# Normalised three-group multi-head attention with gated heads and residual output projection

A Trainium2 kernel in raw Bass, and a series of changes to it. Each change is traced through the code, then its result is given.

`plan` builds one list of steps, `PLAN`, and the engines walk it in order, each issuing its own part of a step. PE projects pair j + 1 in units of one `k` of one token tile into `psP` while it computes scores, transposes and value products for pair j; ACT copies finished tiles into `raw`, and Pool, ACT and DVE turn `raw` into normalised queries and keys, values and gates. The main matrix products use a high part and a low remainder held in float32r buffers. Counting semaphores order the work, and many awaited values come from the positions of steps in `PLAN` through `TURN0`, `VGATE` and `NORM`, or from the chunk counts in `CHUNK0`. At the end the mixed heads are transposed, multiplied by `w_out` and added to `x`.

## The inputs

The reference program's inputs, by name, type and shape:

~~~text
x: float32 [1, 1024, 1024]
norm_g: float32 [1, 1024]
w_in: float32 [1, 1024, 6152]
b_forget: float32 [1, 8]
q_norm_ch: float32 [1, 64]
k_norm_ch: float32 [1, 64]
q_norm_fox: float32 [1, 64]
k_norm_fox: float32 [1, 64]
rel_bias: float32 [1, 8, 257]
w_out: float32 [1, 1536, 1024]
~~~

## The kernel

This version passes the check below. Parts that the changes do not touch are left out, as marked.

~~~python
from contextlib import ExitStack
import numpy as np
import concourse.bass as bass
from concourse import mybir
F32 = mybir.dt.float32
F32R = mybir.dt.float32r
ALU = mybir.AluOpType
ACT = mybir.ActivationFunctionType
AX = mybir.AxisListType
P = 128
SEQ = 1024
DM = 1024
HD = 64
HG = 8
WG = HG * HD
NGROUP = 3
DMIX = NGROUP * WG
RELW = 257
CHUNK = 64
WIN = 5
EPS = 1e-6
BIG_NEG = -1e30
KT = DM // P
TT = SEQ // P
MT = DMIX // P
PAIRS = NGROUP * HG // 2
PPG = HG // 2
NB = PAIRS * 2 * TT
HALF = 512
RING = 3
REVW = P * WIN + P
def group(n):
    return n // (2 * TT * PPG)
def slot(n):
    return (n // TT) % 2
def window(n):
    b = n % TT
    return (max(0, b - WIN + 1), min(b + 1, WIN)) if group(n) == 1 else (0, b + 1)
def score_parts(n):
    k0, nb = window(n)
    w = nb * P
    if w <= HALF:
        return 0, [(0, k0 * P, max(w, 256))]
    off = 256 if w == 640 else 0
    return off, [(off, k0 * P, HALF - off), (HALF, k0 * P + HALF - off, w + off - HALF)]
def chunks(n):
    nb = window(n)[1]
    return [(c, min(4, nb - c)) for c in range(0, nb, 4)]
CHUNK0 = [0]
for _n in range(NB):
    CHUNK0.append(CHUNK0[-1] + len(chunks(_n)))
def extras(j, r):
    found = []
    if r == 0:
        if j:
            found.append([("norm", j, 1)])
        if j + 1 < PAIRS:
            found.append([("weights", j + 1, KT - 2), ("weights", j + 1, KT - 1)])
    if r == 1:
        found += [[("heads", j, 0, 1)], [("vgate", j, 0, 1), ("vgate", j, 1, 0)]]
    if r == 3:
        found.append([("heads", j, 1, 0)])
    if r == 4:
        found.append([("vgate", j, 1, 1)])
    if r == 5:
        found.append([("heads", j, 1, 1)])
    if j + 1 < PAIRS:
        if r in (9, 15) and j + 1 >= PPG:
            found.append([("stats", j + 1, r // 15)])
        if r == 10:
            found.append([("norm", j + 1, 0)])
        if r == 11:
            found += [[("heads", j + 1, 0, 0)], [("vgate", j + 1, 0, 0)]]
    if 13 <= r and j + 2 < PAIRS:
        found.append([("weights", j + 2, k) for k in (2 * (r - 13), 2 * (r - 13) + 1)])
    if r < MT and j + 1 == PAIRS:
        found.append([("wout", 0, r)])
    return found
def plan():
    steps = [("square", 0), ("square", 1)]
    for t in range(TT):
        steps.append(("x", t))
        if t + 2 < TT:
            steps.append(("square", t + 2))
        if t < 4:
            steps += [("weights", 0, 2 * t), ("weights", 0, 2 * t + 1)]
        if t >= 4:
            steps += [("project", 0, t - 4, 0, KT), ("raw", 0, t - 4)]
    for t in range(4, TT):
        steps += [("project", 0, t, 0, KT), ("raw", 0, t)]
    steps += [("norm", 0, 0), ("norm", 0, 1), ("heads", 0, 0, 0), ("vgate", 0, 0, 0)]
    steps += [("weights", 1, k) for k in range(KT - 2)]
    steps.append(("forget", 0))
    for n in range(NB + 3):
        j, r = divmod(n, 2 * TT)
        items = []
        if n < NB:
            items.append([("scores", n)])
        if n >= 3:
            items.append([("fold", n - 3)])
        if 2 <= n < NB + 2:
            items.append([("values", n - 2)])
        if 1 <= n < NB + 1:
            items += [[("turn", n - 1, u)] for u in range(len(chunks(n - 1)))]
        if n < NB:
            items += extras(j, r)
        if r == 0:
            done = 0
        for i, item in enumerate(items):
            steps += item
            if n < NB and j + 1 < PAIRS:
                t, k = divmod(done, KT)
                k1 = min(KT, k + UNIT0[r] + (i + 1) * UNITS[r] // len(items) - done)
                if k1 > k:
                    steps += [("project", j + 1, t, k, k1)] + ([("raw", j + 1, t)] if k1 == KT else [])
                    done += k1 - k
    steps.append(("mixed", 0))
    for t in range(TT):
        if t + 1 < TT:
            steps.append(("mixed", t + 1))
        steps.append(("out", t))
    return steps
UNITS = [4, 4, 5, 5, 5, 4, 4, 3, 5, 5, 5, 4, 4, 4, 3, 0]
UNIT0 = [sum(UNITS[:r]) for r in range(2 * TT + 1)]
assert UNIT0[-1] == KT * TT
PLAN = plan()
def turns_of(step):
    if step[0] == "x":
        return 2
    if step[0] == "heads":
        return 1
    if step[0] == "turn":
        return 1
    if step[0] == "fold":
        return 1
    if step[0] == "mixed":
        return MT // 4
    return 0
TURN0, HI0 = {}, {}
_t = _h = 0
for _s in PLAN:
    TURN0[_s], HI0[_s] = _t, _h
    _t += turns_of(_s)
    _h += turns_of(_s) if _s[0] != "fold" else 0
VGATE = {s[1:]: i for i, s in enumerate(s for s in PLAN if s[0] == "vgate")}
NORM = {s[1:]: i for i, s in enumerate(s for s in PLAN if s[0] == "norm")}
NORM_A = 2 * PPG
def wchunk(step):
    if step[0] == "weights":
        return step[1] * KT + step[2]
    return PAIRS * KT + 2 * step[2]
def build(nc, x, norm_g, w_in, b_forget, q_norm_ch, k_norm_ch, q_norm_fox, k_norm_fox, rel_bias, w_out, out):
    decay_d = nc.dram_tensor("decay_scratch", (HG, SEQ), F32).ap()
    rev_d = nc.dram_tensor("bias_scratch", (HG, REVW), F32).ap()
    skew_d = nc.dram_tensor("skew_scratch", (HG, P, REVW), F32).ap()
    mix_d = nc.dram_tensor("mixed_scratch", (SEQ, DMIX), F32).ap()
    with ExitStack() as ctx:
        def sb(name, shape, dt=F32):
            return ctx.enter_context(nc.sbuf_tensor(name, shape, dt))
        def sem(name):
            return ctx.enter_context(nc.semaphore(name))
        big = sb("big", [P, 2 * MT * DM], F32R)
        hT = [big[:, i * KT * SEQ:(i + 1) * KT * SEQ].rearrange("p (k s) -> p k s", k=KT) for i in range(2)]
        w0 = 2 * KT * SEQ
        wpair = [big[:, w0 + i * KT * HALF:w0 + (i + 1) * KT * HALF].rearrange("p (k c) -> p k c", k=KT)
                 for i in range(2)]
        wo = [big[:, i * MT * DM:(i + 1) * MT * DM].rearrange("p (k c) -> p k c", k=MT) for i in range(2)]
        wraw = sb("wraw", [P, 3, HALF])
        raw = sb("raw", [P, TT, HALF])
        stack = sb("stack", [P, 2, 3, SEQ], F32R)
        vst = sb("vst", [P, 2, TT, P], F32R)
        qks = sb("qks", [P, 2, TT, 2, HD])
        gate = sb("gate", [P, 2, TT, HD])
        zbuf = sb("zbuf", [P, 2, SEQ])
        rbuf = sb("rbuf", [P, 2, SEQ + 1])
        bias = sb("bias", [P, 2, SEQ])
        pt = sb("pt", [P, RING, 4, 2, P], F32R)
        mo = sb("mo", [P, 2, TT, HD])
        ident = sb("ident", [P, P])
        identr = sb("identr", [P, P], F32R)
        foldm = sb("foldm", [P, HD])
        mask = sb("mask", [P, 386], F32R)
        ocopy = sb("ocopy", [P, P])
        osum = sb("osum", [P, 2, P])
        gain = sb("gain", [P, NGROUP])
        small = sb("small", [P, 4, 4])
        xs = sb("xs", [P, 2, 2])
        ms = sb("ms", [P, 32])
        rs = sb("rs", [P, 32])
        mhalf = sb("mhalf", [P, 32])
        bf = sb("bf", [HG, 1])
        psS = ctx.enter_context(nc.psum_tensor("psS", [P, 2, 2 * HALF], F32))
        psT = ctx.enter_context(nc.psum_tensor("psT", [P, 2, HALF], F32))
        psO = ctx.enter_context(nc.psum_tensor("psO", [P, HALF], F32))
        psP = ctx.enter_context(nc.psum_tensor("psP", [P, HALF], F32))
        mixin = raw[:, :, :].rearrange("p a b -> p (a b)")
        mixT = [[stack[:, i, :, :].rearrange("p a b -> p (a b)")[:, q * DMIX:(q + 1) * DMIX] for q in range(2)]
                for i in range(2)]
# ... lines 199 to 212 left out
        s_wk = sem("s_wk")
        s_raw = sem("s_raw")
        s_sq = sem("s_sq")
        s_sum = sem("s_sum")
# ... lines 217 to 250 left out
        s_xr = [sem("s_xr0"), sem("s_xr1")]
        wf_raw = ocopy[:, 0:KT * HG].rearrange("p (k c) -> p k c", k=KT)
        wf_hl = [pt[:, 0, i, 0, 0:KT * HG].rearrange("p (k c) -> p k c", k=KT) for i in range(2)]
        f_rows = [bias[0:HG, 0, :], bias[0:HG, 1, :], rbuf[0:HG, 0, 0:SEQ], rbuf[0:HG, 1, 0:SEQ]]
        rel_row = osum[0:HG, :, :].rearrange("p a b -> p (a b)")
        rev_row = mo[0:HG, :, :, :].rearrange("p a b c -> p (a b c)")[:, 0:REVW]
        gx = bias[:, 1, :]
        xt = [raw[:, 2 * i:2 * i + 2, :].rearrange("p a b -> p (a b)") for i in range(4)]
        def by_head(w):
            return w.rearrange("p (h f c) -> p f h c", h=2, f=4)
        def part(f, s, u):
            return raw[:, 4 * u:4 * u + 4, (4 * s + f) * HD:(4 * s + f + 1) * HD]
        def nslot(n):
            a = 2 * TT * PPG
            return min(n, a), max(0, n - a)
        def last_turn(step):
            return TURN0[step] + turns_of(step)
        def turned(n):
            return last_turn(("turn", n, len(chunks(n)) - 1))
        def bias_loads(n):
            return n // (2 * TT) - PPG + 1
        block = ctx.enter_context(nc.Block())
        @block.sync
        def _(sp):
            def load_mixed(t):
                if t % 4 == 0:
                    sp.wait_ge(s_mo[t // 2], 16 * PAIRS)
                    sp.wait_ge(s_mo[t // 2 + 1], 16 * PAIRS)
                if t >= 2:
                    sp.wait_ge(s_turn, last_turn(("mixed", t - 2)))
                sp.dma_start(mixin[:, (t % 2) * DMIX:(t % 2 + 1) * DMIX],
                             mix_d[t * P:(t + 1) * P, :]).then_inc(s_mx[t % 2], 16)
                if t < 2:
                    sp.wait_ge(s_turn, turned(NB - 2 + t))
                else:
                    sp.wait_ge(s_res, t - 1)
                sp.dma_start(zbuf[:, t % 2, :], x[0, t * P:(t + 1) * P, :]).then_inc(s_xr[t % 2], 16)
            def load_weights(c):
                if c < PAIRS * KT:
                    j, k = divmod(c, KT)
                    g, jj = divmod(j, PPG)
                    src = w_in[0, k * P:(k + 1) * P, g * 4 * WG:(g + 1) * 4 * WG].rearrange(
                        "p (f c) -> p f c", f=4)[:, :, jj * P:(jj + 1) * P]
                    dst = wraw[:, c % 3, :].rearrange("p (f c) -> p f c", f=4)
                elif c < PAIRS * KT + 2 * MT:
                    k, i = divmod(c - PAIRS * KT, 2)
                    src = w_out[0, k * P:(k + 1) * P, i * HALF:(i + 1) * HALF]
                    dst = wraw[:, c % 3, :]
                else:
                    return
                if c >= 3:
# ... lines 302 to 316 left out
            for step in PLAN:
                if step[0] == "x" and step[1] + 4 < TT:
                    t = step[1] + 4
                    sp.wait_ge(s_turn, 2 * (t - 3))
# ... lines 321 to 330 left out
                if step[0] in ("weights", "wout"):
                    for i in range(1 if step[0] == "weights" else 2):
                        load_weights(wchunk(step) + i + 3)
                if step[0] == "heads" and step[1] >= PPG and step[3] == 0:
                    _, j, s, _ = step
                    if j == PPG and s == 0:
                        sp.wait_ge(s_skew, 16 * HG)
                        sp.wait_ge(s_scr, 32)
# ... lines 339 to 341 left out
                    if j // PPG == 1:
                        src = bass.AP(skew_d[head].tensor, head * P * REVW + P - 1, [[REVW - 1, P], [1, P * WIN]])
                        sp.dma_start(bias[:, s, 0:P * WIN], src).then_inc(s_bias[s], 16)
                    else:
                        sp.dma_start(bias[:, s, :], decay_d[head:head + 1, :].broadcast_to([P, SEQ])
                                     ).then_inc(s_bias[s], 16)
                if step[0] == "fold" and step[1] % 4 == 3:
                    n = step[1]
                    h, u = n // TT, n % TT // 4
                    sp.wait_ge(s_evac, last_turn(step))
                    sp.dma_start(mix_d[u * HALF:(u + 1) * HALF, h * HD:(h + 1) * HD].rearrange("(t p) c -> p t c", p=P),
                                 mo[:, slot(n), 4 * u:4 * u + 4, :]).then_inc(s_mo[2 * u + slot(n)], 16)
                    if n == NB - 5:
                        for t in range(2):
                            load_mixed(t)
# ... lines 357 to 365 left out
        def _(pool):
# ... lines 367 to 381 left out
            for step in PLAN:
# ... lines 383 to 387 left out
                if step[0] == "stats":
                    _, j, u = step
                    pool.wait_ge(s_ss, 2 * (j - PPG) + u + 1)
                    nc.gpsimd.tensor_tensor(rs[:, 16 * u:16 * u + 16], ms[:, 16 * u:16 * u + 16], mhalf[:, 0:16],
                                            ALU.pow).then_inc(s_rs, 1)
                if step[0] == "norm" and step[1] < PPG:
                    _, j, u = step
                    pool.wait_ge(s_raw, TT * j + 4 * u + 4)
                    if j:
                        pool.wait_ge(s_turn, last_turn(("heads", j - 1, 1, u)))
                    nc.gpsimd.tensor_copy(
                        qks[:, :, 4 * u:4 * u + 4, :, :].rearrange("p s t f c -> p t s (f c)"),
                        raw[:, 4 * u:4 * u + 4, :].rearrange("p t (s c) -> p t s c", s=2)[:, :, :, 0:P]).then_inc(s_qc, 1)
                    pool.wait_ge(s_qc, NORM[j, u] + 1)
                if step[0] == "vgate" and step[1] // PPG == 1 and step[3] == 0:
                    _, j, s, u = step
                    jj = j - PPG
# ... lines 405 to 410 left out
        def _(act):
            act.wait_ge(s_const, 9)
            nc.scalar.activation(identr[:, :], ident[:, :], ACT.Copy).then_inc(s_const, 1)
            nc.scalar.activation(mask[:, :], bias[:, 0, 0:386], ACT.Copy).then_inc(s_const, 1)
            for step in PLAN:
                kind = step[0]
                if kind == "square":
                    t = step[1]
                    act.wait_ge(s_x[t % 4], 16 * (t // 4 + 1))
                    if t:
                        act.wait_ge(s_xsq, t)
                    if t >= 2:
                        act.wait_ge(s_xn, t - 1)
                    nc.scalar.activation(rbuf[:, 0, 0:SEQ], xt[t % 4], ACT.Square,
                                         accum_out=xs[:, t % 2, 0:1]).then_inc(s_xsq, 1)
                if kind == "x":
                    t = step[1]
                    for u in range(2):
                        m = TURN0[step] + u
                        act.wait_ge(s_turn, m + 1)
                        nc.scalar.activation(hT[0][:, 4 * u:4 * u + 4, t * P:(t + 1) * P],
                                             psT[:, m % 2, :].rearrange("p (k q) -> p k q", k=4),
                                             ACT.Copy).then_inc(s_hi, 1)
                if kind == "forget":
                    act.wait_ge(s_wf, 16)
                    nc.scalar.activation(wf_hl[0], wf_raw, ACT.Copy).then_inc(s_fa, 1)
                    act.wait_ge(s_fd, 3)
                    nc.scalar.activation(f_rows[2], f_rows[1], ACT.Abs).then_inc(s_fa, 1)
                    act.wait_ge(s_fa, 2)
                    nc.scalar.activation(f_rows[2], f_rows[2], ACT.Exp, scale=-1.0).then_inc(s_fa, 1)
                    act.wait_ge(s_fa, 3)
                    nc.scalar.activation(f_rows[3], f_rows[2], ACT.Ln, bias=1.0).then_inc(s_fa, 1)
                if kind in ("weights", "wout"):
                    for i in range(1 if kind == "weights" else 2):
                        c = wchunk(step) + i
                        if kind == "weights":
                            dst = by_head(wpair[0][:, step[2], :])
                            src = wraw[:, c % 3, :].rearrange("p (f h c) -> p f h c", f=4, h=2)
                            if step[1]:
                                act.wait_ge(s_wk, KT * (step[1] - 1) + step[2] + 1)
                        else:
                            dst = wo[0][:, step[2], i * HALF:(i + 1) * HALF]
                            src = wraw[:, c % 3, :]
                            if step[2] == 0:
                                act.wait_ge(s_wk, KT * PAIRS)
                        act.wait_ge(s_wld[c % 3], 16 * (c // 3 + 1))
                        nc.scalar.activation(dst, src, ACT.Copy).then_inc(s_whi, 1)
                if kind == "raw":
                    _, j, t = step
                    i = j * TT + t
                    if t < TT - 1:
                        act.wait_ge(s_proj, j * (TT - 1) + t + 1)
                    else:
                        act.wait_ge(s_wk, KT * (j + 1))
                    if t % 4 == 0 and j:
                        act.wait_ge(s_vlo, VGATE[j - 1, 1, t // 4] + 1)
                        act.wait_ge(s_gate, VGATE[j - 1, 1, t // 4] + 1)
                        norms = NORM[j - 1, t // 4] + 1
                        if j <= PPG:
                            act.wait_ge(s_qc, norms)
                        else:
                            act.wait_ge(s_qn, norms - NORM_A)
                    if j == 0:
                        act.wait_ge(s_turn, 2 * (t // 2 + 5))
                    nc.scalar.activation(raw[:, t, :], psP[:, :], ACT.Copy).then_inc(s_raw, 1)
                if kind == "stats":
                    _, j, u = step
                    act.wait_ge(s_turn, last_turn(("heads", j - 1, 1, u)))
                    act.wait_ge(s_raw, TT * j + 4 * u + 4)
                    nc.scalar.activation(qks[:, :, 4 * u:4 * u + 4, :, :].rearrange("p s t f c -> p t s (f c)"),
                                         raw[:, 4 * u:4 * u + 4, :].rearrange("p t (s c) -> p t s c", s=2)[:, :, :, 0:P],
                                         ACT.Square).then_inc(s_sq, 1)
                if kind == "heads":
                    _, j, s, u = step
                    g = j // PPG
                    m = TURN0[step]
                    cols = slice(u * HALF, (u + 1) * HALF)
                    last = (j - 1) * 2 * TT + (s + 1) * TT
                    if j:
                        act.wait_ge(s_scores, last)
                    else:
                        act.wait_ge(s_fd, 1)
                    act.wait_ge(s_turn, m + 1)
                    nc.scalar.activation(stack[0:HD, s, 0, cols], psT[0:HD, m % 2, :], ACT.Copy,
                                         scale=gain[0:HD, g:g + 1])
                    nc.scalar.activation(stack[0:HD, s, 1, cols], psT[HD:P, m % 2, :], ACT.Copy,
                                         scale=gain[HD:P, g:g + 1])
                    nc.scalar.activation(stack[HD:P, s, 2, cols], psT[HD:P, m % 2, :], ACT.Copy,
                                         scale=gain[HD:P, g:g + 1]).then_inc(s_hi, 1)
                if kind == "vgate":
                    _, j, s, u = step
                    last = (j - 1) * 2 * TT + (s + 1) * TT
                    if j:
                        act.wait_ge(s_pv, CHUNK0[last])
                    nc.scalar.activation(vst[:, s, 4 * u:4 * u + 4, 0:HD], part(2, s, u), ACT.Copy).then_inc(s_vhi, 1)
                    if j:
                        act.wait_ge(s_evac, last_turn(("fold", last - TT + 4 * u + 3)))
                    nc.scalar.activation(gate[:, s, 4 * u:4 * u + 4, :], part(3, s, u), ACT.Tanh,
                                         scale=0.5).then_inc(s_ge, 1)
                if kind == "scores":
                    n = step[1]
                    off, _ = score_parts(n)
                    w = window(n)[1] * P
                    src = psS[:, n % 2, off:off + w]
                    q = n % 4
                    if group(n) == 0:
                        if n >= 2:
                            act.wait_ge(s_turn, turned(n - 2))
                        else:
                            act.wait_ge(s_fd, 4)
                        act.wait_ge(s_scores, n + 1)
                        nc.scalar.activation(zbuf[:, n % 2, 0:w], src, ACT.Sigmoid)
                        nc.scalar.activation(rbuf[:, n % 2, 0:w], src, ACT.Sigmoid, scale=-1.0).then_inc(s_sig, 1)
                    else:
                        act.wait_ge(s_nm, nslot(n)[1] + 1)
                        if n >= 4 + 2 * TT * PPG:
                            act.wait_ge(s_rd, nslot(n)[1] - 3)
                        nc.scalar.activation(zbuf[:, n % 2, 0:w], zbuf[:, n % 2, 0:w], ACT.Exp,
                                             bias=small[:, q, 1:2], accum_out=small[:, q, 2:3]).then_inc(s_exp, 1)
                if kind == "values":
                    n = step[1]
                    act.wait_ge(s_pv, CHUNK0[n + 1])
                    nc.scalar.activation(ocopy[:, :], psO[:, 0:P], ACT.Copy).then_inc(s_oc, 1)
                if kind == "turn":
                    _, n, u = step
                    nb = chunks(n)[u][1]
                    m = TURN0[step]
                    ci = CHUNK0[n] + u
                    if ci >= RING:
                        act.wait_ge(s_pv, ci - RING + 1)
                    act.wait_ge(s_turn, m + 1)
                    nc.scalar.activation(pt[:, ci % RING, 0:nb, 0, :],
                                         psT[:, m % 2, 0:nb * P].rearrange("p (b q) -> p b q", b=nb),
                                         ACT.Copy).then_inc(s_hi, 1)
                if kind == "mixed":
                    t = step[1]
                    if t == 0:
                        act.wait_ge(s_scores, NB)
                    if t >= 2:
                        act.wait_ge(s_oacc, t - 1)
# ... lines 551 to 556 left out
        def _(dve):
# ... lines 558 to 566 left out
            for step in PLAN:
# ... lines 568 to 596 left out
                if kind in ("weights", "wout"):
                    for i in range(1 if kind == "weights" else 2):
                        c = wchunk(step) + i
                        if kind == "weights":
                            hi, lo = (by_head(w[:, step[2], :]) for w in wpair)
                            src = wraw[:, c % 3, :].rearrange("p (f h c) -> p f h c", f=4, h=2)
                        else:
                            hi, lo = (w[:, step[2], i * HALF:(i + 1) * HALF] for w in wo)
                            src = wraw[:, c % 3, :]
                        dve.wait_ge(s_whi, c + 1)
                        nc.vector.tensor_tensor(lo, src, hi.bitcast(F32), ALU.subtract).then_inc(s_wlo, 1)
                if kind == "stats":
# ... lines 609 to 617 left out
                    nc.vector.tensor_scalar(half, half, 1.0 / HD, EPS, ALU.mult, ALU.add).then_inc(s_ss, 1)
                if kind == "norm" and step[1] >= PPG:
                    _, j, u = step
                    dve.wait_ge(s_rs, TT + NORM[j, u] - NORM_A + 1)
# ... lines 622 to 626 left out
                    ins.then_inc(s_qn, 1)
                if kind == "heads":
                    _, j, s, u = step
                    g = j // PPG
# ... lines 631 to 642 left out
                    ).then_inc(s_evac, 1)
                if kind == "vgate":
                    _, j, s, u = step
                    i = VGATE[j, s, u]
# ... lines 647 to 653 left out
                if kind == "scores":
# ... lines 655 to 658 left out
                    if group(n) == 0:
# ... lines 660 to 666 left out
                        nc.vector.tensor_tensor(zbuf[:, n % 2, 0:w], zbuf[:, n % 2, 0:w],
                                                rbuf[:, n % 2, 1:w + 1], ALU.mult).then_inc(s_w, 1)
                    else:
                        i = nslot(n)[1]
                        if n % TT == 0:
# ... lines 672 to 676 left out
                        if i >= 4:
                            dve.wait_ge(s_exp, i - 3)
                        add = bias[:, slot(n), 0:w] if group(n) == 2 else bias[:, slot(n), P * WIN - w:P * WIN]
                        nc.vector.tensor_tensor_reduce(out=zbuf[:, n % 2, 0:w], in0=psS[:, n % 2, off:off + w],
                                                       in1=add, scale=1.0, scalar=-3.0e38, op0=ALU.add, op1=ALU.max,
# ... lines 682 to 701 left out
                if kind == "fold":
# ... lines 703 to 717 left out
                    if group(n):
                        nc.vector.scalar_tensor_tensor(out=mo[:, s, b, :], in0=src, scalar=small[:, n % 4, 3:4],
                                                       in1=gate[:, s, b, :], op0=ALU.mult,
                                                       op1=ALU.mult).then_inc(s_evac, 1)
                    else:
                        nc.vector.tensor_tensor(mo[:, s, b, :], src, gate[:, s, b, :], ALU.mult).then_inc(s_evac, 1)
                if kind == "mixed":
# ... lines 725 to 731 left out
                if kind == "out":
# ... lines 733 to 735 left out
                    if t < 2:
                        dve.wait_ge(s_w, 2 * TT * PPG)
                    else:
                        dve.wait_ge(s_out[t % 2], 16 * (t // 2))
                    nc.vector.tensor_tensor(rbuf[:, t % 2, 0:SEQ], psS[:, t % 2, :], zbuf[:, t % 2, :],
                                            ALU.add).then_inc(s_res, 1)
        @block.tensor
        def _(pe):
            pe.wait_ge(s_const, 11)
            for step in PLAN:
# ... lines 746 to 757 left out
                if kind == "forget":
                    pe.wait_ge(s_fd, 2)
                    pe.wait_ge(s_evac, 2 * TT)
                    for u in range(2):
                        for i, (a, b) in enumerate(((0, 0), (0, 1), (1, 0))):
                            for k in range(KT):
                                ins = nc.tensor.matmul(psS[0:HG, 0, u * HALF:(u + 1) * HALF], wf_hl[a][:, k, :],
                                                       hT[b][:, k, u * HALF:(u + 1) * HALF],
                                                       start=(i == 0 and k == 0), stop=(i == 2 and k == KT - 1))
                    ins.then_inc(s_f, 1)
                if kind == "project":
                    _, j, t, k0, k1 = step
                    i = j * TT + t
                    if i and k0 == 0:
                        pe.wait_ge(s_raw, i)
                    if j == 0 and k0 == 0:
                        pe.wait_ge(s_evac, last_turn(("x", t)))
                    for k in range(k0, k1):
                        if t == 0:
                            pe.wait_ge(s_wlo, KT * j + k + 1)
                        for q, (a, b) in enumerate(((0, 0), (0, 1), (1, 0))):
                            ins = nc.tensor.matmul(psP[:, :], hT[a][:, k, t * P:(t + 1) * P], wpair[b][:, k, :],
                                                   start=(k == 0 and q == 0), stop=(k == KT - 1 and q == 2))
                        if t == TT - 1:
                            ins.then_inc(s_wk, 1)
                    if k1 == KT and t < TT - 1:
                        ins.then_inc(s_proj, 1)
                if kind == "heads":
                    _, j, s, u = step
                    m = TURN0[step]
                    if j < PPG:
                        pe.wait_ge(s_qc, NORM[j, u] + 1)
                    else:
                        pe.wait_ge(s_qn, NORM[j, u] - NORM_A + 1)
                    pe.wait_ge(s_evac, m - 1)
# ... lines 793 to 797 left out
                if kind == "scores":
                    n = step[1]
                    s, b = slot(n), n % TT
                    if b % 4 == 0:
                        pe.wait_ge(s_evac, last_turn(("heads", n // (2 * TT), s, b // 4)))
                    if n >= 2:
                        a, bc = nslot(n - 1)
                        if group(n - 2):
                            pe.wait_ge(s_z, bc)
                        else:
                            pe.wait_ge(s_sig, a)
                    elif n == 0:
# ... lines 810 to 812 left out
                    for pi, (col, key, w) in enumerate(parts):
                        dst = psS[:, n % 2, col:col + w]
                        last = pi == len(parts) - 1
                        masked = group(n) != 1 and last
                        nc.tensor.matmul(dst, qs, stack[:, s, 1, key:key + w], start=True, stop=False)
                        ins = nc.tensor.matmul(dst, qs, stack[:, s, 2, key:key + w], start=False, stop=not masked)
                        if masked:
                            end = off + P * (b + 1) if b else 256
                            m0 = (1 if b else 1 + P) - (group(n) == 2)
                            ins = nc.tensor.matmul(psS[:, n % 2, end - 256:end], identr[:, :], mask[:, m0:m0 + 256],
                                                   start=False, stop=True)
# ... lines 824 to 840 left out
                if kind == "turn":
# ... lines 842 to 845 left out
                    if group(n):
                        pe.wait_ge(s_exp, bc)
                    else:
                        pe.wait_ge(s_w, a)
                    pe.wait_ge(s_evac, m - 1)
# ... lines 851 to 871 left out
                if kind == "out":
                    t = step[1]
                    pe.wait_ge(s_evac, last_turn(("mixed", t)))
                    if t == 0:
                        pe.wait_ge(s_wlo, PAIRS * KT + 2 * MT)
                        pe.wait_ge(s_z, NB - 2 * TT * PPG)
                    if t >= 2:
                        pe.wait_ge(s_res, t - 1)
                    for c in range(2):
                        for k in range(MT):
                            for q, (a, b) in enumerate(((0, 0), (0, 1), (1, 0))):
                                ins = nc.tensor.matmul(psS[:, t % 2, c * HALF:(c + 1) * HALF],
                                                       mixT[t % 2][a][:, k * P:(k + 1) * P],
                                                       wo[b][:, k, c * HALF:(c + 1) * HALF],
                                                       start=(k == 0 and q == 0), stop=(k == MT - 1 and q == 2))
                    ins.then_inc(s_oacc, 1)
_INS = ["x", "norm_g", "w_in", "b_forget", "q_norm_ch", "k_norm_ch", "q_norm_fox", "k_norm_fox", "rel_bias", "w_out"]
def kernel(**inputs):
# ... lines 890 to 895 left out
    for name in _INS:
        a = _np.ascontiguousarray(inputs[name])
        arrays[f"in_{name}_dram"] = a
        args.append(nc.dram_tensor(f"in_{name}_dram", a.shape, _mybir.dt.from_np(a.dtype), kind="ExternalInput").ap())
    args.append(nc.dram_tensor("out_0_dram", (1, SEQ, DM), _mybir.dt.float32, kind="ExternalOutput").ap())
# ... lines 901 to 904 left out
~~~

## The check

Each version is built for the chip and then run in the instruction-level simulator with its race detector on. The run must end, and the outputs must be finite and agree with the reference within bounds. A version can fail by a data race (a PSUM bank conflict among them), a semaphore race, a deadlock, NaN or inf, wrong values, a read of memory that it has not written, or a refusal by the build. The simulator fills memory that was never written with NaN and refuses most reads of bytes that still belong to an earlier tile.

## Change 1, to the kernel above

~~~diff
--- before.py
+++ after.py
@@ -476,7 +476,6 @@
                 if kind == "stats":
                     _, j, u = step
                     act.wait_ge(s_turn, last_turn(("heads", j - 1, 1, u)))
-                    act.wait_ge(s_raw, TT * j + 4 * u + 4)
                     nc.scalar.activation(qks[:, :, 4 * u:4 * u + 4, :, :].rearrange("p s t f c -> p t s (f c)"),
                                          raw[:, 4 * u:4 * u + 4, :].rearrange("p t (s c) -> p t s c", s=2)[:, :, :, 0:P],
                                          ACT.Square).then_inc(s_sq, 1)
~~~

The change removes the wait on `s_raw` from the ACT branch of `stats`, leaving the wait on `s_turn` ahead of the `Square` that reads `raw` into `qks`. Two things are to be checked: whether the copies into `raw[:, 4:8, :]` are ordered before the `stats` read with `u` of 1 by some remaining wait, and whether those into `raw[:, 0:4, :]` are likewise for `u` of 0.

ACT itself writes `raw`, in `nc.scalar.activation(raw[:, t, :], psP[:, :], ACT.Copy).then_inc(s_raw, 1)`. For j = 5 those copies fall in n = 65 to 78. `raw(5, 7)` ends n = 78 and `stats(5, 1)` is in n = 79. Tiles 4 to 6 are covered: `raw(5, 7)` awaits `s_wk`, and PE opened tile 7 only after `s_raw` reached 47.

Tile 7 is not. Between, ACT awaits `s_nm` and `s_rd` for scores 79, `s_pv` for values 77, and `s_pv` and `s_turn` for turn 78. These rest on older ACT work: the Exp of n = 78, the copies of turn 77, the weight copies of n = 78 that DVE awaited through `s_whi`, and the work behind fold 76, awaited through `pe.wait_ge(s_evac, m - 1)`. The `s_turn` left in `stats` belongs to `heads(4, 1, 1)`. The Trainium skill's VectorE page counts a same-engine read after write as needing a semaphore.

For `u` of 0, `project(5, 4)` opens after `s_raw` reaches 44, and `raw(5, 4)`, ahead of `stats(5, 0)` in n = 73, awaits `s_proj` of 40. That half is ordered; the read of `raw[:, 7, :]` races.

Verdict: it fails with a data race.

Result: the version failed with a data race.

~~~text
RaceCondition: Single-core race (core 0)
READ(raw) without proper synchronization with prior op WRITE(raw) which is Activation instruction #574, but this READ is only synchronized with Activation instructions through #573.
Prior Instruction I-1979 : ACT Activation wait:S[s_wk]>=48 out=[dt.float32@raw_set+3584:[[4096, 128], [1, 512]]] in=[dt.float32@psP_set:[[512, 128], [1, 512]], 0, 1, 0] func=ActivationFunctionType.Copy  update:S[s_raw]++1
Current Instruction I-1992 : ACT Activation wait:S[s_turn]>=205 out=[dt.float32@qks_set+512:[[2048, 128], [128, 4], [1024, 2], [1, 128]]] in=[dt.float32@raw_set+2048:[[4096, 128], [256, 8], [1, 128]], 0, 1, 0] func=ActivationFunctionType.Square  update:S[s_sq]++1
~~~

## Change 2, to the kernel above

~~~diff
--- before.py
+++ after.py
@@ -104,16 +104,16 @@
             items += [[("turn", n - 1, u)] for u in range(len(chunks(n - 1)))]
         if n < NB:
             items += extras(j, r)
-        if r == 0:
-            done = 0
+        at, units = (UNIT0[r], UNITS[r]) if n < NB and j + 1 < PAIRS else (0, 0)
+        done = 0
         for i, item in enumerate(items):
             steps += item
-            if n < NB and j + 1 < PAIRS:
-                t, k = divmod(done, KT)
-                k1 = min(KT, k + UNIT0[r] + (i + 1) * UNITS[r] // len(items) - done)
-                if k1 > k:
-                    steps += [("project", j + 1, t, k, k1)] + ([("raw", j + 1, t)] if k1 == KT else [])
-                    done += k1 - k
+            until = (i + 1) * units // len(items) if i + 1 < len(items) else units
+            while done < until:
+                t, k = divmod(at + done, KT)
+                k1 = min(KT, k + until - done)
+                steps += [("project", j + 1, t, k, k1)] + ([("raw", j + 1, t)] if k1 == KT else [])
+                done += k1 - k
     steps.append(("mixed", 0))
     for t in range(TT):
         if t + 1 < TT:
~~~

The change rewrites how `plan` spreads `project` units over items, counting `done` within each `n` and letting one item cross into the next tile through a `while` loop. Two things are to be checked: whether every pair's `project` steps cover each `k` of each tile once and in order, and whether `psP` passes safely through `s_proj` and `s_raw` when `raw` and the next `project` share an item.

In each `n` that has a next pair, `at` is `UNIT0[r]` and `done` runs from 0 to `UNITS[r]`, because the last item sets `until` to `units`. The loop runs only while `done < until`, so each step has `k1` above `k`, and `min(KT, k + until - done)` ends it at the tile's end. `UNIT0[r + 1]` is `UNIT0[r] + UNITS[r]`, so sixteen values of `r` give units 0 to 63 once each and in order. For the last pair and for `n >= NB`, `units` is 0.

`raw(j, t)` awaits `s_proj` of `j * (TT - 1) + t + 1`, or `s_wk` of `KT * (j + 1)` for tile 7. The next tile's first step has `k0 == 0` and awaits `s_raw` of `j * TT + t + 1`. PE thus hands `psP` to ACT and takes it back by count, whatever item holds the steps.

Tiles end inside r = 3, 5, 7, 9, 10 and 12, always on an item carrying one unit. `raw(j, 3)` lies in r = 7 and `raw(j, 7)` in r = 14, ahead of the `stats` steps in r = 9 and 15.

Verdict: it passes the check.

Result: the version passed the check.

## Change 3, to the kernel above

This one passes the check and is taken as given; later changes start from it.

~~~diff
--- before.py
+++ after.py
@@ -57,7 +57,7 @@
         if j + 1 < PAIRS:
             found.append([("weights", j + 1, KT - 2), ("weights", j + 1, KT - 1)])
     if r == 1:
-        found += [[("heads", j, 0, 1)], [("vgate", j, 0, 1), ("vgate", j, 1, 0)]]
+        found += [[("vgate", j, 1, 0)], [("heads", j, 0, 1)], [("vgate", j, 0, 1)]]
     if r == 3:
         found.append([("heads", j, 1, 0)])
     if r == 4:
~~~

## Change 4, on top of change 3

~~~diff
--- before.py
+++ after.py
@@ -105,15 +105,18 @@
         if n < NB:
             items += extras(j, r)
         if r == 0:
-            done = 0
+            done = rest = 0
         for i, item in enumerate(items):
             steps += item
             if n < NB and j + 1 < PAIRS:
                 t, k = divmod(done, KT)
                 k1 = min(KT, k + UNIT0[r] + (i + 1) * UNITS[r] // len(items) - done)
-                if k1 > k:
+                rest -= 1
+                if k1 > k and rest < 0:
                     steps += [("project", j + 1, t, k, k1)] + ([("raw", j + 1, t)] if k1 == KT else [])
                     done += k1 - k
+                    if k1 == KT:
+                        rest = REST
     steps.append(("mixed", 0))
     for t in range(TT):
         if t + 1 < TT:
@@ -121,6 +124,7 @@
         steps.append(("out", t))
     return steps
 UNITS = [4, 4, 5, 5, 5, 4, 4, 3, 5, 5, 5, 4, 4, 4, 3, 0]
+REST = 1
 UNIT0 = [sum(UNITS[:r]) for r in range(2 * TT + 1)]
 assert UNIT0[-1] == KT * TT
 PLAN = plan()
~~~

The change adds a counter `rest`, set to `REST` when a tile's `raw` step is emitted, so that the next item emits no `project` step. Two things are to be checked: whether all `KT * TT` units of a pair are emitted before `done` is reset at `r == 0`, and whether each `raw` step precedes in `PLAN` the `stats` step that awaits its `s_raw` count.

After a tile's `raw`, `rest` is 1. The next item takes it to 0 and emits nothing; the one after takes it to -1 and may emit. A skipped item leaves `done` alone, and `k1` is formed from `UNIT0[r] + ... - done`, so its units join a later step. Ends at 8, 16, 24, 32 and 40 fall where a later item of that `r`, or of r = 2, makes them up. The end at 48 is the fourth of five items in r = 10, so r = 10 stops at 48, and r = 11's first item emits the missing unit. The end at 56 is the third of four in r = 12, made up by r = 13's first item. r = 14 starts at 61 and its last item reaches 64, before the reset.

`stats(j, 0)` is in r = 9 and awaits `s_raw` of 8j + 4; `raw(j, 3)` follows r = 7's second item. `stats(j, 1)` is in r = 15 and awaits 8j + 8; `raw(j, 7)` ends r = 14. ACT walks `PLAN` in order, so both counts come from copies it has already issued. Ahead of the `weights` steps of r = 13, 14 and 15 `done` is 60, 63 and 64, so the tile 7 units behind their `s_wk` counts are listed earlier too.

Verdict: it passes the check.

Result: the version passed the check.
